# A change to a kernel

A Trainium2 kernel in raw Bass. Each change is traced through the code before it is run; then its result is given, and at the end why.

## The inputs

From the reference program:

~~~python
D_MODEL = 1024
BATCH = 1
SEQ = 256
DEPTH = 1
N_META = 16
MIX_WIDTH = D_MODEL
POOL_WIDTH = MIX_WIDTH // 2
POOL_WINDOWS = (2, 4, 8, 16)
N_POOL_GROUPS = 4
POOL_GROUP = POOL_WIDTH // N_POOL_GROUPS
GLA_HEADS = 4
GLA_VDIM = MIX_WIDTH - POOL_WIDTH
GLA_HEAD_V = GLA_VDIM // GLA_HEADS
GLA_KDIM = GLA_VDIM // 2
GLA_HEAD_K = GLA_KDIM // GLA_HEADS
GATE_RANK = 16
GATE_NORMALIZER = 16.0
CHUNK = 64
N_GROUPS = 4
EXPERTS_PER_GROUP = 4
N_EXPERTS = N_GROUPS * EXPERTS_PER_GROUP
TOP_K_IN_GROUP = 2
EXPERT_HIDDEN = D_MODEL // 4
EPS = 1e-6
IN_COLS = POOL_WIDTH + 2 * GLA_KDIM + 2 * GLA_VDIM + GATE_RANK
SPLIT_POINTS = (POOL_WIDTH,
                POOL_WIDTH + GLA_KDIM,
                POOL_WIDTH + 2 * GLA_KDIM,
                POOL_WIDTH + 2 * GLA_KDIM + GLA_VDIM,
                POOL_WIDTH + 2 * GLA_KDIM + 2 * GLA_VDIM)
DEPTH_2 = 2
GRID_W = 64
CTX_LEN = 256
HEAD_DIM = 64
MIX_WIDTH_2 = D_MODEL
A_HEADS = 6
A_KV = 2
A_WINDOW = 128
A_BLOCK = 128
def setup_inputs(seed=0):
    out = dict(first_inputs(seed))
    for name, value in second_inputs(seed + 1).items():
        if name != "x":
            out[name + "_2"] = value
    return out
def setup_inputs(seed=0):
    import zlib
    import numpy as np
    out = dict(_drawn_inputs(seed))
    spreads = {}
    factors = {'b_router_group': 6.407,
     'b_router_expert': 8.0,
     'b_ada_2': 2.781,
     'norm_ffn1_2': 8.0,
     'norm_mix_2': 8.0,
     'q_norm_glob_2': 8.0,
     'k_norm_glob_2': 8.0,
     'sink_win_2': 8.0,
     'rpb_nbr_2': 8.0,
     'norm_ffn2_2': 8.0,
     'norm_final_2': 2.821}
    for name, (base, spread) in spreads.items():
        noise = np.random.default_rng([zlib.crc32(name.encode()), seed]).standard_normal(out[name].shape)
        drawn = base * np.exp(spread * noise) if base else spread * noise
        out[name] = __import__('jax').numpy.asarray(drawn.astype(out[name].dtype))
    for name, factor in factors.items():
        out[name] = (out[name] * factor).astype(out[name].dtype)
    return out
~~~

## The kernel

This version passes the check below. Parts that the changes do not touch are left out, as marked.

~~~python
from contextlib import ExitStack
import numpy as np
import concourse.bass as bass
from concourse import mybir
ALU = mybir.AluOpType
ACT = mybir.ActivationFunctionType
F32 = mybir.dt.float32
F32R = mybir.dt.float32r
AX_X = mybir.AxisListType.X
P = 128
D = 1024
KD = D // P
N_META, SEQ, CTX = 16, 256, 256
# ... lines 14 to 30 left out
A_HEADS, B_HEADS, C_HEADS = 6, 4, 6
HEADS = A_HEADS + B_HEADS + C_HEADS
KA, VA, KB, VB, KC, VC = 8, 9, 10, 11, 12, 15
# ... lines 34 to 37 left out
UNIT = 16 * P
# ... lines 39 to 46 left out
def shape_constants():
# ... lines 48 to 64 left out
    inv = np.float32(10000.0) ** (-np.arange(n_freq, dtype=np.float32) / n_freq)
# ... lines 66 to 82 left out
        self.sem, self.base = sem, base
    def at(self, n):
        return self.base + n
# ... lines 86 to 88 left out
def program(nc, a, out):
    with ExitStack() as ctx:
# ... lines 91 to 93 left out
        def signal(role, total):
            if role not in counted:
                counted[role] = [sem(role), 0]
            s, base = counted[role]
            counted[role][1] += total
            return Signal(s, base)
# ... lines 100 to 128 left out
        root_one = sb("root_one", [P, 1])
        ident, ones_d = base[:, 0:128], base[:, 128:256]
        one, eps, rank = base[:, 256:257], base[:, 257:258], base[:, 258:262]
# ... lines 132 to 155 left out
                    ("prob", [P, 3, 4], F32), ("combT", [16, T1], F32), ("lgT", [20, T1], F32),
                    ("comb_hi", [16, T1], F32R), ("comb_lo", [16, T1], F32R), ("pick", [16, 16], F32R)])
        R3 = carve([("hf_hi", [P, FFN_F, T2], F32R), ("hf_lo", [P, FFN_F, T2], F32R)])
# ... lines 159 to 165 stand in the diff
         sT, S) = R1.values()
        oT = RG["oT"]
        hm_hi, hm_lo, comb = R2.values()
        wr, wr_hi, wr_lo, rb, lg, r4a, r4b, r4c, oh_g, r1a, r1b, r1c, pg, r16, oh1, prob, combT, lgT, comb_hi, comb_lo, pick = RR.values()
        hf_hi, hf_lo = R3.values()
        proj2, k_sw, vt, s, pT, bias_rev, att, sink, neg_sink, st = R4.values()
# ... lines 172 to 177 left out
        def streamed(name, units, groups, elems):
            u0 = sum(x["units"] for x in stream)
            g0 = sum(x["groups"] for x in stream)
            d = dict(name=name, units=units, groups=groups, elems=elems, u0=u0, g0=g0)
            stream.append(d)
            return d
        st_in1 = streamed("in1", 8, 8, UNIT)
        st_out1 = streamed("out1", 4, 4, UNIT)
        st_moe_a = streamed("moe_a", MOE_F, MOE_F, UNIT)
        st_moe_b = streamed("moe_b", 16, 8, UNIT)
        layers = []
        for l in range(2):
            layers.append(dict(
                f1a=streamed("f1a", FFN_F, FFN_F, UNIT), f1b=streamed("f1b", 16, 8, 11 * P),
                q=streamed("q", 4, 4, UNIT), kv=streamed("kv", 5, 5, UNIT), out=streamed("out", 4, 4, UNIT),
                f2a=streamed("f2a", FFN_F, FFN_F, UNIT), f2b=streamed("f2b", 16, 8, 11 * P)))
        elems_of = [x["elems"] for x in stream for _ in range(x["units"])]
        N_UNITS = len(elems_of)
# ... lines 196 to 198 left out
        hi_done = signal("hi_done", 0)
        lo_done = signal("lo_done", 0)
        unit_done = signal("unit_done", 0)
        acc_free = signal("acc_free", 0)
        ada_full = [sem("ada_full_0"), sem("ada_full_1")]
        ada_mac = signal("ada_mac", 0)
        ada_sum = signal("ada_sum", 0)
        mod_done = signal("mod_done", 0)
        dve_chain = signal("dve_chain", 0)
        act_chain = signal("act_chain", 0)
        pool_chain = signal("pool_chain", 0)
        pe_chain = signal("pe_chain", 0)
        ld_rows, ld_x, ld_ctx = sem("ld_rows"), sem("ld_x"), sem("ld_ctx")
        ld_small = sem("ld_small")
        ld_router, ld_att, ld_bias, st_out = sem("ld_router"), sem("ld_att"), sem("ld_bias"), sem("st_out")
        N_ROWS = 1 + len(VEC) + 2 + 2
        norms = []
        for name in ("mix1", "ffn1", "end1", "l0a", "l0b", "l0c", "l1a", "l1b", "l1c", "end2"):
            norms.append(dict(name=name, sq=signal("norm_sq", 8), ms=signal("norm_ms", 8), root=signal("norm_root", 1),
                              rstd=signal("norm_rstd", 1), t=signal("norm_t", 8), w=signal("norm_w", 8),
                              hi=signal("norm_hi", 0 if "end" in name else 8),
                              lo=signal("norm_lo", 0 if "end" in name else 8)))
        norm_of = {n["name"]: n for n in norms}
        def ffn_signals(n, weighted=False):
            return dict(silu=signal("silu", n), comb=signal("weighted", n if weighted else 0), hi=signal("hidden_hi", n),
                        lo=signal("hidden_lo", n))
# ... lines 225 to 228 left out
        turned = signal("turned", 12)
        rows_out = signal("rows_out", 12)
        y_ready = [signal("y_ready", 8)]
        ev = {k: sem("ev_" + k) for k in (
            "low_zero", "low_split", "low_sum", "low_out", "win_zero", "windows", "z_sum", "z_ln", "b_sum", "exps",
            "keys", "pooled_sum", "pooled_out", "chunk_turned", "chunk_rows", "scores", "scores_out", "causal",
            "o_sum", "o_out", "chunk_state", "state", "silu_r", "o_sq", "o_ms", "o_root", "r_split", "gla_out", "gla_hi", "gated", "logits", "logits_out", "logits_turned", "g_shift", "g_exp",
            "e_shift", "e_exp", "shares", "shares_turned", "shares_out", "share_sum", "share_out", "share_out_odd")}
        def row(h, m, c0, c1):
            return h[:, m, c0:c1] if isinstance(m, int) else h[:, bass.ds(m, 1), c0:c1].rearrange("p o t -> p (o t)")
# ... lines 239 to 242 left out
        for l in range(2):
            n = len(score_units(l))
            pairs = 16 if l == 0 else 8
            attn.append(dict(
                units=score_units(l), pairs=pairs, pre_sq=signal("at_pre_sq", 3), pre_pe=signal("at_pre_pe", 15),
# ... lines 248 to 254 stand in the diff
               2: [("norm", KB), ("value", VB), ("rope", 3)], 3: [("rope", 4), ("rope", KB)], 4: [("value", VC)],
               5: [("value", VC + 1), ("value", VC + 2)]}
# ... lines 257 to 261 left out
        def taken_with(tile):
            return 0 if tile < KA else (tile - KA) // 2 + 1
        def score_banks(l, i):
            return 2 * ((layers[l]["out"]["g0"] + i) % 2)
        def queries_of(t):
            return ((0, SEQ), (SEQ, T2)) if t is None else ((0, T2),)
        def pair_done(l, i):
            u = attn[l]["units"]
            return u[i][1] != 0
        def pair_index(l, i):
            return i if attn[l]["units"][i][1] is None else (8 if l == 0 else 0) + attn[l]["units"][i][0]
        def y_cols(l, i):
            c0 = SEQ if attn[l]["units"][i][1] is None else 0
            return slice(c0, c0 + 256)
        def kind(n):
            return "A" if n < A_HEADS else "B" if n < A_HEADS + B_HEADS else "C"
        def key_tile(n):
# ... lines 279 to 282 left out
            kv = n // 3 if kind(n) == "A" else (n - A_HEADS) // 2
            which = 0 if kind(n) == "A" else 1
            if HD * kv == off:
                return proj2[off:off + HD, KA if which == 0 else KB, :]
            return k_sw[off:off + HD, which, :]
        def value_cols(n, j):
            if kind(n) == "A":
                t, kv = 0, n // 3
            elif kind(n) == "B":
                t, kv = 1, (n - A_HEADS) // 2
            else:
                m = n - A_HEADS - B_HEADS
                t, kv = 2 + m // 2, m % 2
# ... lines 296 to 312 left out
        def _(sp):
# ... lines 314 to 333 left out
            def linear(stg, w, col0=0, units=None):
                wv = w.rearrange("(k p) n -> p k n", p=P)
                for i in units or range(stg["units"]):
                    def parts(r, i=i):
                        v = r.rearrange("p (k n) -> p k n", k=KD)
                        c = col0 + 2 * P * i
                        return [(v[:, 0:4, :], wv[:, 0:4, c:c + 2 * P]), (v[:, 4:8, :], wv[:, 4:8, c:c + 2 * P])]
                    unit(stg["u0"] + i, (stg["u0"] + i) % 2, parts)
# ... lines 342 to 392 left out
            for l in range(2):
# ... lines 394 to 403 left out
                sp.dma_start(att[:, :], a["att"]).then_inc(ld_att, 16)
                sp.dma_start(sink[:, :], a["sink_win_2"][l:l + 1, :].to_broadcast([P, A_HEADS])).then_inc(ld_att, 16)
# ... lines 406 to 414 left out
                linear(L["kv"], a["w_in_2"][l], D, range(3, 5))
                linear(L["out"], a["w_out_2"][l])
# ... lines 417 to 421 left out
        def _(act):
            chain = [0]
            def link(ins):
                chain[0] += 1
                ins.then_inc(act_chain.sem, 1)
                act.wait_ge(act_chain.sem, chain[0])
            def split_hi(u, slot, elems):
                if isinstance(u, int) and u >= N_UNITS:
                    return
                act.wait_ge(raw_full[slot], 32 * (u // 2) + 32 if isinstance(u, int) else u * 16 + (32 - 16 * slot))
                need(act, unit_done, u - 1)
                nc.scalar.copy(w_hi[:, slot, 0:elems], raw[:, slot, 0:elems]).then_inc(hi_done.sem, 1)
            def next_hi(stg, i, j, per=4):
                u = stg["u0"] + per * i + j + 2
                slot = (stg["u0"] + j) % 2
                if isinstance(u, int):
                    if u < N_UNITS:
                        split_hi(u, slot, elems_of[u])
                else:
                    split_hi(u, slot, stg["elems"])
# ... lines 442 to 451 left out
            def square(nm, k, slot, h, T, first=0):
                n = norm_of[nm]
# ... lines 454 to 460 stand in the diff
                    if squares and i:
                        act.wait_ge(acc_free.sem, acc_free.at(stg["g0"] + i))
# ... lines 463 to 469 stand in the diff
            def norm(nm, after, h, T, first=0, scale=None, shift=None, dest=None, splits=((0, None),), rows_squared=KD,
                     behind=None):
# ... lines 472 to 476 left out
                nc.scalar.activation(rstd[:, 0:T], ps[:, 5, 0:T], ACT.Sqrt, bias=eps).then_inc(n["root"].sem, 1)
                for k in range(KD):
# ... lines 479 to 482 left out
                    for q, (c0, c1) in enumerate(splits):
                        ins = nc.scalar.activation(o[:, c0:c1], tmp_a[:, k % 2, c0:c1], ACT.Identity, scale=scale(k, q),
                                                   bias=shift(k, q) if shift else 0.0)
                    ins.then_inc(n["w"].sem, 1)
                    if behind:
                        act.wait_ge(n["w"].sem, n["w"].at(k + 1))
                        behind(k)
            def ffn_up(stg, sig, T, n_units, hi, l, ada):
                first, per = ADA[ada] if ada else (0, 0)
                plan = ada_plan(per)
                def step(i, j, work):
# ... lines 494 to 498 left out
                    act.wait_ge(unit_done.sem, stg["u0"] + n + 1)
# ... lines 500 to 542 left out
            nc.scalar.activation(lga[:, :, :], lga[:, :, :], ACT.Ln, bias=one).then_inc(ev["z_ln"], 1)
# ... lines 544 to 546 left out
            for t in range(2):
                for c0, n in CHUNKS:
                    ins = nc.scalar.activation(kend[:, t, c0:c0 + n], lgb[:, t, c0:c0 + n], ACT.Exp, scale=-1.0,
                                               bias=lgb[:, t, c0 + n - 1:c0 + n])
# ... lines 551 to 560 left out
            for h in range(4):
                nc.scalar.activation(proj1[:, 4 + h, :], ps[:, h, 0:T1], ACT.Sqrt, scale=float(D // P),
                                     bias=eps).then_inc(ev["o_root"], 1)
# ... lines 564 to 570 left out
            nc.scalar.activation(r4b[:, :, :], r4a[:, :, :], ACT.Exp).then_inc(ev["g_exp"], 1)
            act.wait_ge(ev["e_shift"], 1)
            nc.scalar.activation(prob[:, :, :], r4c[:, :, :], ACT.Exp).then_inc(ev["e_exp"], 1)
# ... lines 574 to 579 left out
            norm("end1", end_of(st_moe_b), h1, SEQ, first=N_META, scale=lambda k, q: vec[:, fin + k:fin + k + 1], dest=h2, splits=((0, SEQ),), rows_squared=KD - 1,
                 behind=lambda k: square("l0a", k, k % 2, h2, T2))
# ... lines 582 to 586 left out
            for l in range(2):
                L, A = layers[l], attn[l]
                last = l == 1
                TQ = SEQ if last else T2
                modulated(f"l{l}a", layers[0]["f2b"] if last else st_moe_b, l, 0, T2, KD - 1 if last else KD)
                ffn_up(L["f1a"], L["sig"][0], T2, FFN_F, hf_hi, l, "l1_f1a" if last else "f1a")
                ffn_down(L["f1b"], 0, None if last else "f1b", (f"l{l}b", h2, T2))
                modulated(f"l{l}b", L["f1b"], l, 3, T2, KD - 1)
                linear(L["q"], ada=None if last else "q")
                def pre_square(t):
                    i = NORM_TILES.index(t)
                    Tn = T2 if t == KB else TQ
                    act.wait_ge(acc_free.sem, acc_free.at(L["kv"]["g0"] + taken_with(t)))
# ... lines 600 to 602 left out
                def pre_work(i):
# ... lines 604 to 606 left out
                    for x in PRE.get(i, []):
# ... lines 608 to 611 left out
                        if what == "norm":
                            Tn = T2 if t == KB else TQ
                            ins = nc.scalar.activation(tmp_b[:, NORM_TILES.index(t) % 2, 0:Tn], ps[:, pre_bank(x), 0:Tn],
                                                       ACT.Sqrt, scale=1.0 if t == KB else float(HD), bias=eps)
                        else:
                            ins = nc.scalar.copy(vt[:, V_TILES.index(t), :, :],
                                                 ps[:, pre_bank(x), :].rearrange("p (t d) -> p t d", t=4))
# ... lines 619 to 630 stand in the diff
                    j, t = A["units"][i]
                    b, x, nq = score_banks(l, i), i % 3, len(queries_of(t))
                    act.wait_ge(A["logits"].sem, A["logits"].at(i + 1))
                    if i >= 3:
                        act.wait_ge(A["turned"].sem, A["turned"].at(i - 2))
                    for h in range(2):
# ... lines 637 to 645 stand in the diff
                    nc.scalar.copy(pT[:, i % 2, 0, :], ps[:, 4, :]).then_inc(A["pt_first"].sem, 1)
                def yhi(i):
# ... lines 648 to 660 stand in the diff
                ffn_down(L["f2b"], 1, None if last else "f2b", ("end2", h2, SEQ) if last else ("l1a", h2, T2))
            fin = VEC["final2"][0]
            norm("end2", end_of(layers[1]["f2b"]), h2, SEQ, scale=lambda k, q: vec[:, fin + k:fin + k + 1], dest=h2, splits=((0, SEQ),),
                 rows_squared=KD - 1)
        @block.vector
        def _(dve):
            chain = [0]
            def link(ins):
                chain[0] += 1
                ins.then_inc(dve_chain.sem, 1)
                dve.wait_ge(dve_chain.sem, chain[0])
            tt, ts, stt = nc.vector.tensor_tensor, nc.vector.tensor_scalar, nc.vector.scalar_tensor_tensor
            def split_lo(u, slot, elems):
                dve.wait_ge(hi_done.sem, u + 1)
                tt(w_lo[:, slot, 0:elems], raw[:, slot, 0:elems], w_hi[:, slot, 0:elems].bitcast(F32),
                   ALU.subtract).then_inc(lo_done.sem, 1)
            def next_lo(stg, i, j, per=4):
                u = stg["u0"] + per * i + j + 2
                slot = (stg["u0"] + j) % 2
                if isinstance(u, int):
                    if u < N_UNITS:
                        split_lo(u, slot, elems_of[u])
                else:
                    split_lo(u, slot, stg["elems"])
            def ada_quarter(j, quarter):
                slot = quarter % 2
                dve.wait_ge(ada_full[slot], 32 * j + 16 * (quarter // 2) + 16)
                for kk in range(2):
                    k = 2 * quarter + kk
                    for v in range(2):
                        if k == 0:
                            if v == 0:
                                need(dve, ada_sum, j)
                            ins = ts(ada_acc[:, v, :], ada_w[:, slot, kk, :], sc_c[:, k, v:v + 1], None, ALU.mult)
                        else:
                            dve.wait_ge(ada_mac.sem, 16 * j + 2 * k + v - 1)
                            ins = stt(out=ada_acc[:, v, :], in0=ada_w[:, slot, kk, :], scalar=sc_c[:, k, v:v + 1],
                                      in1=ada_acc[:, v, :], op0=ALU.mult, op1=ALU.add)
                        ins.then_inc(ada_mac.sem, 1)
            def ada_out(j):
# ... lines 701 to 703 left out
                tt(mod[:, v, :], ps[:, 4, 0:2 * nj].rearrange("p (t v) -> p t v", v=2), b_ada[:, v, :],
                   ALU.add).then_inc(mod_done.sem, 1)
            def norm(nm, h, T, first=0, split=True):
                n = norm_of[nm]
                dve.wait_ge(n["root"].sem, n["root"].at(1))
                nc.vector.reciprocal(rstd[:, 0:T], rstd[:, 0:T]).then_inc(n["rstd"].sem, 1)
                dve.wait_ge(n["rstd"].sem, n["rstd"].at(1))
                def t_row(k):
                    if k >= 2:
                        dve.wait_ge(n["w"].sem, n["w"].at(k - 1))
                    tt(tmp_a[:, k % 2, 0:T], h[:, k, first:first + T], rstd[:, 0:T], ALU.mult).then_inc(n["t"].sem, 1)
# ... lines 715 to 721 left out
            def ffn_up(stg, sig, T, n_units, ada, weighted=False):
                first, per = ADA[ada] if ada else (0, 0)
                plan = ada_plan(per)
                def step(i, j, work):
# ... lines 726 to 732 left out
                    if weighted:
                        e = 2 * i + j // 2
                        ce = comb[:, e, :] if isinstance(e, int) else comb[:, bass.ds(e, 1), :].rearrange("p o t -> p (o t)")
                        tt(tmp_a[:, j % 2, 0:T], tmp_a[:, j % 2, 0:T], ce, ALU.mult).then_inc(sig["comb"].sem, 1)
                        dve.wait_ge(sig["comb"].sem, sig["comb"].at(n + 1))
                    need(dve, sig["lo"], n - 1)
                    tt(tmp_b[:, j % 2, 0:T], tmp_a[:, j % 2, 0:T], ps[:, 2 * (g % 2) + 1, 0:T], ALU.mult).then_inc(acc_free.sem, 1)
# ... lines 740 to 748 left out
                if ada and n_units % 4 == 0:
                    ada_out(first + per * nb - 1)
                for j in range(n_units % 4):
                    step(nb, j, False)
                    if j == 0 and ada:
                        ada_out(first + per * nb - 1)
            def ffn_down(stg, add, ada):
                first, per = ADA[ada] if ada else (0, 0)
                plan = ada_plan(per)
                def body(i):
                    for j in range(4):
# ... lines 760 to 763 left out
                        if j % 2:
                            m = 2 * i + j // 2
                            dve.wait_ge(unit_done.sem, stg["u0"] + 4 * i + j + 1)
                            add(m, ps[:, 2 * ((stg["g0"] + j // 2) % 2), :]).then_inc(acc_free.sem, 1)
# ... lines 768 to 771 left out
                if ada:
                    ada_out(first + per * 4 - 1)
            def add_plain(m, acc):
                return tt(row(h1, m, 0, T1), acc[:, 0:T1], row(h1, m, 0, T1), ALU.add)
            def add_gated(T):
                def add(m, acc):
                    for v in range(T // SEQ):
                        c0 = SEQ * v
                        g = gate[:, m, v:v + 1] if isinstance(m, int) else gate[:, bass.ds(m, 1), v:v + 1].rearrange("p o t -> p (o t)")
                        ins = stt(out=row(h2, m, c0, c0 + SEQ), in0=acc[:, c0:c0 + SEQ], scalar=g,
# ... lines 782 to 788 stand in the diff
                    work, complete = ada_of_unit(ada, i)
                    if complete is not None:
                        ada_out(complete)
                    u, g = stg["u0"] + i, stg["g0"] + i
                    dve.wait_ge(unit_done.sem, u + 1)
# ... lines 794 to 800 stand in the diff
            dve.wait_ge(turned.sem, turned.at(1))
            nc.vector.tensor_copy(vec[:, :], ps[:, 0, 0:VEC_ROWS]).then_inc(rows_out.sem, 1)
# ... lines 803 to 818 left out
            split_lo(0, 0, UNIT)
            split_lo(1, 1, UNIT)
# ... lines 821 to 825 left out
            linear(st_in1, to_proj1, "in1")
# ... lines 827 to 832 left out
            link(tt(win_b[:, :, 1:n], win_a[:, :, 1:n], win_a[:, :, 0:n - 1], ALU.add))
            link(tt(win_a[:, 1:4, 3:n], win_b[:, 1:4, 3:n], win_b[:, 1:4, 1:n - 2], ALU.add))
            link(tt(win_b[:, 2:4, 7:n], win_a[:, 2:4, 7:n], win_a[:, 2:4, 3:n - 4], ALU.add))
            link(tt(win_a[:, 3:4, 15:n], win_b[:, 3:4, 15:n], win_b[:, 3:4, 7:n - 8], ALU.add))
            for g, w in enumerate((win_b, win_a, win_b, win_a)):
                ins = tt(w[:, g, PAD:n], w[:, g, PAD:n], cnt[:, g, :], ALU.mult)
            link(ins)
            for g, w in enumerate((win_b, win_a, win_b, win_a)):
# ... lines 841 to 862 left out
            tt(kt[:, :, :], kt[:, :, :], proj1[:, 6:8, :], ALU.mult).then_inc(ev["keys"], 1)
# ... lines 864 to 872 left out
            for n, (c0, L) in enumerate(CHUNKS):
                dve.wait_ge(ev["scores"], n + 1)
# ... lines 875 to 898 left out
            stt(out=proj1[:, 12:16, :], in0=oT[:, :, :], scalar=vec[:, gw:gw + 1], in1=proj1[:, 12:16, :], op0=ALU.mult,
                op1=ALU.mult).then_inc(ev["gated"], 1)
            dve.wait_ge(ev["gated"], 1)
            for h in range(4):
                dve.wait_ge(ev["o_root"], h + 1)
                link(nc.vector.reciprocal(proj1[:, 4 + h, :], proj1[:, 4 + h, :]))
                tt(oT[:, h, :], proj1[:, 12 + h, :], proj1[:, 4 + h, :], ALU.mult).then_inc(ev["gla_out"], 1)
# ... lines 906 to 952 left out
            for t in range(3):
                ins = tt(r16[:, t, :].rearrange("p (g k) -> p g k", g=4),
                         oh_g[:, t, :].rearrange("p (g o) -> p g o", o=1).to_broadcast([P, 4, 4]),
                         r4a[:, t, :].rearrange("p (o k) -> p o k", o=1).to_broadcast([P, 4, 4]), ALU.mult)
# ... lines 957 to 971 left out
            def modulation(l, nw, m, after):
# ... lines 973 to 976 left out
                for v in range(2):
                    ins = stt(out=coef[:, :, v], in0=mod[:, t0 + 8:t0 + 16, v], scalar=1.0, in1=vec[:, w0:w0 + 8],
                              op0=ALU.add, op1=ALU.mult)
                link(ins)
            def gates(l, m, by):
                t0 = 72 * l + 8 * m + 16
                need(dve, mod_done, {0: 6, 3: 12, 6: 18}[m] + ADA_CHUNKS * l)
                link(ts(gate[:, :, :], mod[:, t0:t0 + 8, :], by, None, ALU.mult))
            for l in range(2):
                L, A = layers[l], attn[l]
                last = l == 1
                TQ = SEQ if last else T2
                modulation(l, "ffn1", 0, layers[0]["f2b"] if last else st_moe_b)
                norm(f"l{l}a", h2, T2)
                ffn_up(L["f1a"], L["sig"][0], T2, FFN_F, "l1_f1a" if last else "f1a")
                gates(l, 0, 0.5)
                ffn_down(L["f1b"], add_gated(T2), None if last else "f1b")
                modulation(l, "mix", 3, L["f1b"])
                norm(f"l{l}b", h2, T2)
                gates(l, 3, 1.0)
# ... lines 997 to 1002 stand in the diff
                        if what == "norm":
                            k = NORM_TILES.index(t)
                            Tn = T2 if t == KB else TQ
                            dve.wait_ge(A["pre_act"].sem, A["pre_act"].at(pre_count(("norm", "value"), n + 1)))
                            nc.vector.reciprocal(tmp_b[:, k % 2, 0:Tn], tmp_b[:, k % 2, 0:Tn]).then_inc(A["pre_inv"].sem, 1)
                            dve.wait_ge(A["pre_inv"].sem, A["pre_inv"].at(k + 1))
                            w0 = VEC["k_norm" if t == KB else "q_norm"][0] + l
                            stt(out=proj2[:, t, 0:Tn], in0=proj2[:, t, 0:Tn], scalar=vec[:, w0:w0 + 1],
                                in1=tmp_b[:, k % 2, 0:Tn], op0=ALU.mult, op1=ALU.mult).then_inc(A["normed"].sem, 1)
                        elif what == "rope":
                            dve.wait_ge(A["pre_pe"].sem, A["pre_pe"].at(n + 1))
                            tt(tmp_a[:, 0, 0:SEQ], proj2[:, t, 0:SEQ], cos, ALU.mult)
                            tt(tmp_a[:, 1, 0:SEQ], ps[:, pre_bank(x), 0:SEQ], sin, ALU.mult).then_inc(A["rot"].sem, 1)
                            dve.wait_ge(A["rot"].sem, A["rot"].at(pre_count(("rope",), n + 1)))
# ... lines 1017 to 1030 stand in the diff
                    link(nc.vector.reduce_max(top, ps[:, b:b + 2, :].rearrange("p h (q k) -> p (h q) k", q=nq), AX_X))
                    if kind(2 * j) == "A":
                        ns, sk = [v[:, 2 * j:2 * j + 2].rearrange("p (h o) -> p h o", o=1).to_broadcast([P, 2, nq])
                                  for v in (neg_sink, sink)]
                        link(stt(out=by_head(low), in0=by_head(top), scalar=-1.0, in1=ns, op0=ALU.mult, op1=ALU.min))
                        tt(by_head(shifted), by_head(low), sk, ALU.add).then_inc(A["logits"].sem, 1)
                    else:
                        ts(low, top, -1.0, None, ALU.mult).then_inc(A["logits"].sem, 1)
                def sums(i):
                    j, t = A["units"][i]
# ... lines 1041 to 1048 stand in the diff
                def ylo(i):
                    p = pair_index(l, i)
                    dve.wait_ge(A["yhi"].sem, A["yhi"].at(p + 1))
# ... lines 1052 to 1066 stand in the diff
                            m, c0 = 2 * i + t, SEQ * v
                            ins = stt(out=h2[:, m, c0:c0 + SEQ], in0=acc[:, t, c0:c0 + SEQ], scalar=gate[:, m, v:v + 1],
                                      in1=h2[:, m, c0:c0 + SEQ], op0=ALU.mult, op1=ALU.add)
                    return ins
                linear(L["out"], add_h2, None if last else "out")
                modulation(l, "ffn2", 6, L["out"])
                norm(f"l{l}c", h2, TQ)
                ffn_up(L["f2a"], L["sig"][1], TQ, FFN_F, None if last else "f2a")
                gates(l, 6, 0.5)
                ffn_down(L["f2b"], add_gated(TQ), None if last else "f2b")
# ... lines 1077 to 1081 left out
        def _(pool):
            chain = [0]
            def link(ins):
                chain[0] += 1
                ins.then_inc(pool_chain.sem, 1)
                pool.wait_ge(pool_chain.sem, chain[0])
# ... lines 1088 to 1110 left out
            for n, (c0, L) in enumerate(CHUNKS):
# ... lines 1112 to 1120 left out
            for l in range(2):
# ... lines 1122 to 1126 left out
                pool.wait_ge(ld_att, (l + 1) * 32)
                pool.wait_ge(ld_bias, (l + 1) * 16 * GRID_H * C_HEADS)
                by_head = bias_rev[:, :, :].rearrange("p q (h k) -> p (q h) k", k=SEQ)
                tt(by_head, by_head, nbr_mask.rearrange("p (o k) -> p o k", o=1).to_broadcast([P, 2 * C_HEADS, SEQ]),
                   ALU.add).then_inc(A["bias"].sem, 1)
# ... lines 1132 to 1141 stand in the diff
        @block.tensor
        def _(pe):
            mm = nc.tensor.matmul
            def turn(dst, src, n):
                return nc.tensor.transpose(dst, src, ident[0:n, 0:n])
            def products(acc, slot, cols, moving, T, first, last):
                n = len(moving)
                for i, (c, (m_hi, m_lo)) in enumerate(zip(cols, moving)):
# ... lines 1150 to 1152 left out
                    ins = mm(acc, w2, m_hi, start=False, stop=(last and i == n - 1))
# ... lines 1154 to 1180 left out
            def linear(stg, T, ready=None, squares=None, ada=None, tail=None, behind=None, i0=0):
                for i in range(i0, stg["units"]):
                    u, g = stg["u0"] + i, stg["g0"] + i
                    begin(u, g)
                    two_tiles(u, g % 2, lambda t, k: 2 * P * k + P * t, T, ready if i == 0 else None)
                    if i == 0 and tail is not None:
                        ada_sums(tail)
                    complete = ada_of_unit(ada, i)[1]
                    if complete is not None:
                        ada_sums(complete)
                    if behind:
                        behind(i)
                    if squares and i:
                        for k in (2 * i - 2, 2 * i - 1):
                            mean_square(squares, k, k % 2, T, k == 0, False)
# ... lines 1196 to 1207 left out
                    two_tiles(stg["u0"] + j, (stg["g0"] + j) % 2, lambda t, k: 8 * P * t + P * k, T,
                              ready if isinstance(i, int) and i == 0 and j == 0 else None)
# ... lines 1210 to 1297 left out
            for n, (c0, L) in enumerate(CHUNKS):
# ... lines 1299 to 1308 left out
                ins.then_inc(ev["scores"], 1)
# ... lines 1310 to 1359 left out
            for l in range(2):
                L, A = layers[l], attn[l]
                last = l == 1
# ... lines 1363 to 1368 left out
                def pre_work(i):
                    for x in PRE.get(i, []):
                        what, t = x
                        n, bank = PRE_ORDER.index(x), pre_bank(x)
                        if n == 0:
                            pe.wait_ge(ld_att, (l + 1) * 32)
# ... lines 1375 to 1379 left out
                        pe.wait_ge(acc_free.sem, acc_free.at(L["kv"]["g0"] + taken_with(t)))
# ... lines 1381 to 1392 left out
                linear(L["kv"], T2, tail=None if last else 15, behind=pre_work)
                N = len(A["units"])
                def ready_for(i):
                    j, t = A["units"][i]
# ... lines 1397 to 1402 left out
                    if i < 2:
                        pe.wait_ge(acc_free.sem, acc_free.at(L["kv"]["g0"] + 4 + i))
                def scores(i):
                    j, t = A["units"][i]
                    b = score_banks(l, i)
                    ready_for(i)
                    if i >= 2:
                        pe.wait_ge(A["exped"].sem, A["exped"].at(i - 1))
                    edged = t is not None and kind(2 * j) != "B"
                    if t is None:
                        for q in range(2):
                            for h in range(2):
                                off, c = HD * h, SEQ + P * q
                                ins = mm(ps[:, b + h, SEQ * q:SEQ * q + SEQ], proj2[off:off + HD, j, c:c + P],
                                         key_tile(2 * j + h)[:, SEQ:T2], start=True, stop=True)
                    else:
                        for h in range(2):
                            off, c = HD * h, P * t
                            ins = mm(ps[:, b + h, :], proj2[off:off + HD, j, c:c + P], key_tile(2 * j + h), start=True,
                                     stop=not edged)
                        if kind(2 * j) == "C":
                            pe.wait_ge(A["bias"].sem, A["bias"].at(1))
                        for h in range(2 if edged else 0):
                            if kind(2 * j) == "A":
                                c0 = P * (1 - t)
                                ins = mm(ps[:, b + h, c0:c0 + P], ident, win_edge[t], start=False, stop=True)
                            else:
                                m = 2 * j + h - A_HEADS - B_HEADS
                                ins = mm(ps[:, b + h, 0:SEQ], mirror, bias_rev[:, t, SEQ * m:SEQ * m + SEQ], start=False, stop=True)
# ... lines 1432 to 1437 stand in the diff
                            done = A["pt_second" if h else "pt_first"]
                            pe.wait_ge(done.sem, done.at(i))
                        if t is None:
                            for k in range(2):
                                for q in range(2):
                                    ins = turn(ps[:, 4 + h, SEQ * k + P * q:SEQ * k + P * q + P],
                                               s[:, x, h, SEQ * q + P * k:SEQ * q + P * k + P], P)
                        else:
                            for k in range(4):
                                ins = turn(ps[:, 4 + h, P * k:P * k + P], s[:, x, h, P * k:P * k + P], P)
                    ins.then_inc(A["turned"].sem, 1)
                def values(i):
                    j, t = A["units"][i]
                    p, x = pair_index(l, i), i % 2
                    pe.wait_ge(A["pt_first"].sem, A["pt_first"].at(i + 1))
                    pe.wait_ge(A["pt_second"].sem, A["pt_second"].at(i + 1))
                    if p >= 2 and t != 1:
                        pe.wait_ge(A["ylo"].sem, A["ylo"].at(p - 1))
                    n, k0, c0 = (SEQ, 2, 0) if t is None else (P, 0, P * t)
                    kts = T2 // n
                    for k in range(kts):
                        for h in range(2):
                            ins = mm(ps[HD * h:HD * h + HD, 6 + p % 2, c0:c0 + n], value_cols(2 * j + h, k0 + k),
                                     pT[:, x, h, n * k:n * k + n], start=(k == 0), stop=(k == kts - 1))
                    if pair_done(l, i):
                        ins.then_inc(A["o"].sem, 1)
                u_out, g_out = L["out"]["u0"], L["out"]["g0"]
                def open_out(k0, k1):
                    for k in range(k0, k1):
                        if k == 0:
                            begin(u_out, g_out)
                            pe.wait_ge(A["exped"].sem, A["exped"].at(N - 1))
                        pe.wait_ge(A["ylo"].sem, A["ylo"].at(A["pairs"] - KD + k + 1))
                        for t in range(2):
                            ins = products(ps[:, 2 * (g_out % 2) + t, 0:TQ], u_out % 2, [2 * P * k + P * t],
                                           rows_of(u_hi, u_lo, k, 1, TQ), TQ, k == 0, k == KD - 1)
                    if k1 == KD:
# ... lines 1475 to 1483 stand in the diff
                        open_out(0, 2)
                    if i == N + 1:
# ... lines 1486 to 1495 stand in the diff
                ffn_up(L["f2a"], TQ, FFN_F, norm_of[f"l{l}c"]["lo"], None if last else "f2a")
                ffn_down(L["f2b"], L["sig"][1], TQ, 11, hf_hi, hf_lo, FFN_F, None if last else "f2b",
                         "end2" if last else "l1a", TQ)
# ... lines 1499 to 1542 left out
~~~

## The check

Each version is built for the chip and then run in the instruction-level simulator with its race detector on. The run must end, and the outputs must be finite and agree with the reference within bounds. A version can fail by a data race, a semaphore race, a deadlock, NaN or inf, wrong values, a read of memory that it has not written, or a refusal by the build. The simulator fills memory that was never written with NaN and refuses most reads of bytes that still belong to an earlier tile.

## Change 1, to the kernel above

~~~diff
--- before.py
+++ after.py
@@ -159,7 +159,7 @@
         R4 = carve([("proj2", [P, PROJ2, T2], F32), ("k_sw", [P, 2, T2], F32), ("vt", [P, 5, 4, P], F32),
                     ("s", [P, 3, 2, T2], F32), ("pT", [P, 2, 2, T2], F32), ("bias_rev", [P, 2, C_HEADS * SEQ], F32),
                     ("att", [P, 1408], F32), ("sink", [P, A_HEADS], F32), ("neg_sink", [P, A_HEADS], F32),
-                    ("st", [P, 3, 4, 4], F32)])
+                    ("st", [P, 4, 4, 4], F32)])
         RO = carve([("o_rows", [P, 2, D], F32)])
         x_rows, meta_rows, ctx_rows, vec_rows, bada_rows = R0.values()
         (proj1, glr_raw, glr_hi, glr_lo, glr, wgu, win_a, win_b, cnt, poolw, lga, lgb, qz, kt, kend, v_tok, k_tok,
@@ -248,7 +248,7 @@
                 pre_act=signal("at_pre_act", 8), pre_inv=signal("at_pre_inv", 3), normed=signal("at_normed", 3),
                 rot=signal("at_rotated", 7), roped=signal("at_roped", 7), k_sw=signal("at_k_sw", 2),
                 bias=signal("at_bias", 1), scores=signal("at_scores", n), logits=signal("at_logits", n),
-                exped=signal("at_exped", n), inv=signal("at_inv", n), probs=signal("at_probs", n),
+                exped=signal("at_exped", n), inv=signal("at_inv", n), halved=signal("at_first_probs", n), probs=signal("at_probs", n),
                 turned=signal("at_turned", n), pt_first=signal("at_pt_first", n), pt_second=signal("at_pt_second", n),
                 o=signal("at_o", pairs), yhi=signal("at_yhi", pairs), ylo=signal("at_ylo", pairs)))
         PRE = {0: [("rope", 0), ("rope", 1), ("rope", 2)], 1: [("norm", 3), ("norm", 4), ("value", VA), ("rope", KA)],
@@ -454,7 +454,7 @@
                 if not isinstance(k, int) or k >= 2:
                     act.wait_ge(n["ms"].sem, n["ms"].at(k - 1))
                 nc.scalar.activation(tmp_b[:, slot, 0:T], row(h, k, first, first + T), ACT.Square).then_inc(n["sq"].sem, 1)
-            def linear(stg, squares=None, ada=None, behind=None):
+            def linear(stg, squares=None, ada=None, behind=None, keep_last=False):
                 for i in range(stg["units"]):
                     for c, quarter in ada_of_unit(ada, i)[0]:
                         ada_load(0, c, quarter)
@@ -463,7 +463,7 @@
                         for k in (2 * i - 2, 2 * i - 1):
                             square(squares[0], k, k % 2, *squares[1:])
                     u = stg["u0"] + i + 2
-                    if u < N_UNITS:
+                    if u < N_UNITS and not (keep_last and i == stg["units"] - 1):
                         split_hi(u, u % 2, elems_of[u])
                     if behind:
                         behind(i)
@@ -619,12 +619,14 @@
                         ins.then_inc(A["pre_act"].sem, 1)
                     if i == 1:
                         pre_square(KB)
-                    if i in (2, 4):
-                        w, t = ((0, KA), (1, KB))[i // 2 - 1]
+                    if i in (2, 3):
+                        w, t = ((0, KA), (1, KB))[i - 2]
                         act.wait_ge(A["roped"].sem, A["roped"].at(4 if i == 2 else 7))
                         nc.scalar.copy(k_sw[0:HD, w, :], proj2[HD:P, t, :])
                         nc.scalar.copy(k_sw[HD:P, w, :], proj2[0:HD, t, :]).then_inc(A["k_sw"].sem, 1)
-                linear(L["kv"], behind=pre_work)
+                    if i == 3:
+                        nc.scalar.activation(root_one[:, :], one, ACT.Exp)
+                linear(L["kv"], behind=pre_work, keep_last=True)
                 pre_work(5)
                 N = len(A["units"])
                 def exps(i):
@@ -637,9 +639,9 @@
                         for q, (c0, c1) in enumerate(queries_of(t)):
                             e = h * nq + q
                             ins = nc.scalar.activation(s[:, x, h, c0:c1], ps[:, b + h, c0:c1], ACT.Exp,
-                                                       bias=st[:, x, 1, e:e + 1], accum_out=st[:, x, 2, e:e + 1])
+                                                       bias=st[:, i % 4, 1, e:e + 1], accum_out=st[:, i % 4, 2, e:e + 1])
                     if kind(2 * j) == "A":
-                        ins = nc.scalar.activation(st[:, x, 3, 0:2 * nq], st[:, x, 3, 0:2 * nq], ACT.Exp)
+                        ins = nc.scalar.activation(st[:, i % 4, 3, 0:2 * nq], st[:, i % 4, 3, 0:2 * nq], ACT.Exp)
                     ins.then_inc(A["exped"].sem, 1)
                 def outs(i):
                     act.wait_ge(A["turned"].sem, A["turned"].at(i + 1))
@@ -648,13 +650,16 @@
                     p = pair_index(l, i)
                     act.wait_ge(A["o"].sem, A["o"].at(p + 1))
                     nc.scalar.copy(u_hi[:, A["units"][i][0], y_cols(l, i)], ps[:, 6 + p % 2, 0:256]).then_inc(A["yhi"].sem, 1)
-                for i in range(N + 3):
+                for i in range(N + 4):
                     if i < N:
                         exps(i)
-                    if 2 <= i < N + 2:
-                        outs(i - 2)
-                    if i >= 3 and pair_done(l, i - 3):
-                        yhi(i - 3)
+                    if i == 1:
+                        u = L["out"]["u0"] + 1
+                        split_hi(u, u % 2, UNIT)
+                    if 3 <= i < N + 3:
+                        outs(i - 3)
+                    if i >= 4 and pair_done(l, i - 4):
+                        yhi(i - 4)
                 linear(L["out"], (f"l{l}c", h2, TQ), ada=None if last else "out")
                 modulated(f"l{l}c", L["out"], l, 6, TQ, KD - 2)
                 ffn_up(L["f2a"], L["sig"][1], TQ, FFN_F, hf_hi, 1, None if last else "f2a")
@@ -782,7 +787,7 @@
                                   in1=row(h2, m, c0, c0 + SEQ), op0=ALU.mult, op1=ALU.add)
                     return ins
                 return add
-            def linear(stg, take, ada=None, tail=None, behind=None):
+            def linear(stg, take, ada=None, tail=None, behind=None, keep_last=False):
                 for i in range(stg["units"]):
                     if i == 0 and tail is not None:
                         ada_out(tail)
@@ -794,7 +799,7 @@
                     take(i, ps[:, 2 * (g % 2):2 * (g % 2) + 2, :]).then_inc(acc_free.sem, 1)
                     for c, quarter in work:
                         ada_quarter(c, quarter)
-                    if u + 2 < N_UNITS:
+                    if u + 2 < N_UNITS and not (keep_last and i == stg["units"] - 1):
                         split_lo(u + 2, u % 2, elems_of[u + 2])
                     if behind:
                         behind(i)
@@ -997,6 +1002,9 @@
                 linear(L["q"], lambda i, acc: ts(proj2[:, 2 * i:2 * i + 2, 0:TQ], acc[:, :, 0:TQ], HD ** -0.5, None, ALU.mult),
                        None if last else "q")
                 def pre_work(i):
+                    if i == 0:
+                        dve.wait_ge(ld_att, (l + 1) * 32)
+                        link(ts(neg_sink[:, :], sink[:, :], -1.0, None, ALU.mult))
                     for x in PRE.get(i, []):
                         what, t = x
                         n = PRE_ORDER.index(x)
@@ -1017,14 +1025,12 @@
                             tt(proj2[:, t, 0:SEQ], tmp_a[:, 0, 0:SEQ], tmp_a[:, 1, 0:SEQ], ALU.add).then_inc(A["roped"].sem, 1)
                             dve.wait_ge(A["roped"].sem, A["roped"].at(pre_count(("rope",), n + 1)))
                 linear(L["kv"], lambda i, acc: nc.vector.tensor_copy(proj2[:, 8 + 2 * i:10 + 2 * i, :], acc),
-                       tail=None if last else 15, behind=pre_work)
+                       tail=None if last else 15, behind=pre_work, keep_last=True)
                 N = len(A["units"])
-                dve.wait_ge(ld_att, (l + 1) * 32)
-                link(ts(neg_sink[:, :], sink[:, :], -1.0, None, ALU.mult))
                 def logits(i):
                     j, t = A["units"][i]
                     b, x, nq = score_banks(l, i), i % 3, len(queries_of(t))
-                    top, low, shifted = st[:, x, 0, 0:2 * nq], st[:, x, 1, 0:2 * nq], st[:, x, 3, 0:2 * nq]
+                    top, low, shifted = st[:, i % 4, 0, 0:2 * nq], st[:, i % 4, 1, 0:2 * nq], st[:, i % 4, 3, 0:2 * nq]
                     def by_head(v):
                         return v.rearrange("p (h q) -> p h q", h=2)
                     dve.wait_ge(A["scores"].sem, A["scores"].at(i + 1))
@@ -1041,8 +1047,12 @@
                     x, n = i % 3, 2 * len(queries_of(t))
                     dve.wait_ge(A["exped"].sem, A["exped"].at(i + 1))
                     if kind(2 * j) == "A":
-                        link(tt(st[:, x, 2, 0:n], st[:, x, 2, 0:n], st[:, x, 3, 0:n], ALU.add))
-                    nc.vector.reciprocal(st[:, x, 0, 0:n], st[:, x, 2, 0:n]).then_inc(A["inv"].sem, 1)
+                        link(tt(st[:, i % 4, 2, 0:n], st[:, i % 4, 2, 0:n], st[:, i % 4, 3, 0:n], ALU.add))
+                    nc.vector.reciprocal(st[:, i % 4, 0, 0:n], st[:, i % 4, 2, 0:n]).then_inc(A["inv"].sem, 1)
+                    dve.wait_ge(A["inv"].sem, A["inv"].at(i + 1))
+                    for q, (c0, c1) in enumerate(queries_of(t)):
+                        ins = ts(s[:, x, 0, c0:c1], s[:, x, 0, c0:c1], st[:, i % 4, 0, q:q + 1], None, ALU.mult)
+                    ins.then_inc(A["halved"].sem, 1)
                 def outs(i):
                     dve.wait_ge(A["turned"].sem, A["turned"].at(i + 1))
                     nc.vector.tensor_copy(pT[:, i % 2, 1, :], ps[:, 5, :]).then_inc(A["pt_second"].sem, 1)
@@ -1052,15 +1062,18 @@
                     j = A["units"][i][0]
                     tt(u_lo[:, j, y_cols(l, i)], ps[:, 6 + p % 2, 0:256], u_hi[:, j, y_cols(l, i)].bitcast(F32),
                        ALU.subtract).then_inc(A["ylo"].sem, 1)
-                for i in range(N + 3):
+                for i in range(N + 4):
                     if i < N:
                         logits(i)
                     if 1 <= i < N + 1:
                         sums(i - 1)
-                    if 2 <= i < N + 2:
-                        outs(i - 2)
-                    if i >= 3 and pair_done(l, i - 3):
-                        ylo(i - 3)
+                    if i == 2:
+                        u = L["out"]["u0"] + 1
+                        split_lo(u, u % 2, UNIT)
+                    if 3 <= i < N + 3:
+                        outs(i - 3)
+                    if i >= 4 and pair_done(l, i - 4):
+                        ylo(i - 4)
                 def add_h2(i, acc):
                     for t in range(2):
                         for v in range(TQ // SEQ):
@@ -1132,10 +1145,8 @@
                 for i, (j, t) in enumerate(A["units"]):
                     x, nq = i % 3, len(queries_of(t))
                     pool.wait_ge(A["inv"].sem, A["inv"].at(i + 1))
-                    for h in range(2):
-                        for q, (c0, c1) in enumerate(queries_of(t)):
-                            e = h * nq + q
-                            ins = nc.gpsimd.tensor_scalar(s[:, x, h, c0:c1], s[:, x, h, c0:c1], st[:, x, 0, e:e + 1], None, ALU.mult)
+                    for q, (c0, c1) in enumerate(queries_of(t)):
+                        ins = nc.gpsimd.tensor_scalar(s[:, x, 1, c0:c1], s[:, x, 1, c0:c1], st[:, i % 4, 0, nq + q:nq + q + 1], None, ALU.mult)
                     ins.then_inc(A["probs"].sem, 1)
                 norm(f"l{l}c", TQ)
                 ffn_up(layers[l]["sig"][1], TQ, FFN_F, hf_hi, hf_lo)
@@ -1432,6 +1443,7 @@
                     ins.then_inc(A["scores"].sem, 1)
                 def turns(i):
                     t, x = A["units"][i][1], i % 3
+                    pe.wait_ge(A["halved"].sem, A["halved"].at(i + 1))
                     pe.wait_ge(A["probs"].sem, A["probs"].at(i + 1))
                     for h in range(2):
                         if i >= 1:
@@ -1475,9 +1487,10 @@
                         ins.then_inc(unit_done.sem, 1)
                 scores(0)
                 pre_work(5)
+                scores(1)
+                scores(2)
                 pe.wait_ge(A["pre_act"].sem, A["pre_act"].at(8))
-                scores(1)
-                for i in range(2, N + 3):
+                for i in range(3, N + 4):
                     if i < N:
                         scores(i)
                     if i == N:
@@ -1486,10 +1499,10 @@
                         open_out(2, 4)
                     if i == N + 2:
                         open_out(4, 6)
-                    if i < N + 2:
-                        turns(i - 2)
-                    if i >= 3:
-                        values(i - 3)
+                    if i < N + 3:
+                        turns(i - 3)
+                    if i >= 4:
+                        values(i - 4)
                 open_out(6, KD)
                 linear(L["out"], TQ, squares=f"l{l}c", ada=None if last else "out", i0=1)
                 norm(f"l{l}c", TQ, KD - 2)
~~~

### Trace

1. The hunks in order.
- `st` goes from 3 to 4 slots.
- A new role `halved` is added.
- ACT `linear` gains `keep_last`.
- The KB half of `k_sw` moves from ACT `pre_work(4)` to `pre_work(3)`, with a one-column Exp into `root_one`.
- `exps` uses `st[:, i % 4]`.
- ACT `outs` and `yhi` run one trip later, and `split_hi` of `out.u0+1` moves to trip 1.
- DVE `linear` gains `keep_last`, and `neg_sink` moves to `pre_work(0)`.
- `sums` scales `s[:, x, 0]`. DVE `split_lo` moves to trip 2, and DVE `outs`/`ylo` run later.
- Pool scales only `s[:, x, 1]`.
- PE `turns` waits on `halved`, scores run three ahead, and the `pre_act` wait follows `scores(2)`.

2. `st` has 4 rows of 4 columns per slot, and 2*nq is at most 4, so every index fits. Growth is 64 bytes per partition. The carve limit is in lines left out, and the growth is small.

3. Can `logits(i)` overwrite `st[i%4,0]` while Pool still reads it for unit i-4? For i=4, `logits(4)` waits for `scores` 5. On PE, `scores(4)` is in trip 4, behind `turns(0)` of trip 3, which waits `halved.at(1)` and `probs.at(1)`. Pool's read of slot 0 is therefore over. For i=23 the same chain gives `turns(19)` in trip 22 before `scores(23)`. DVE's own scalar read is covered by `halved`. The accumulator column 2 is written by `exps(i)` after `logits(i)`, and `sums(i-4)` precedes that on DVE with its result already awaited. Four slots match the new depth.

4. `s` still has three slots: is that enough at depth three? `exps(3)` writes slot 0 and waits `A["turned"].at(i - 2)` = 1, so `turns(0)` has finished reading. `turns(0)` itself waited on both scalers. In a middle trip, `exps(10)` waits for 8, covering units 0 to 7, and unit 7 holds slot 1 as unit 10 does. No overlap remains.

5. That wait raises a deadlock question. PE trip 3 is `scores(3)`, `turns(0)`. `scores(3)` waits `exped.at(2)`, given by `exps(1)`. `turns(0)` waits `halved` 1, given in DVE trip 1 after `logits(1)`. Then `exps(3)` can run. In trip i, `turns(i-3)` needs the copies of unit i-4, made in ACT and DVE trip i-1. ACT there first passes `exps(i-1)`, needing `turns(i-4)` from PE trip i-1. DVE first passes `logits(i-1)` and `sums(i-2)`, needing only `scores(i-1)` and `exps(i-2)`. All producers lie earlier, so the cycle does not close.

6. The split between the scalers: DVE writes `s[:, x, 0, c0:c1]` with scalar column q, Pool writes half 1 with column `nq+q`. These equal the old `e = h * nq + q`. For nq=2 the columns are 0,1 and 2,3; for nq=1 they are 0 and 1. DVE waits `inv.at(i+1)` after the reciprocal, which meets the Trainium skill's Vector engine page warning that a same-engine read of a fresh `[P,1]` scalar needs a semaphore. Pool waits the same `inv`, which follows `exped`. All operands are SBUF, legal for GpSimd. `halved` is incremented once per unit, n in all, as declared.

7. PSUM banks 4 and 5: `turns(i)` waits for the copies of unit i-1. `pT[i%2]` is rewritten by `outs(i)` after `turned` i+1. `turns(i)` is in PE trip i+3 and `values(i-2)` in trip i+2. The Trainium skill's TensorE page states that matmuls complete in program order, so the old pT readers are done.

8. Moving the `pre_act.at(8)` wait: `scores` writes only `score_banks`, banks 0 to 3, and `turns(0)` and `values(0)` stay behind the wait. `scores(1)` waits for the fifth take through `at(g0+4+1)`. `scores(2)` waits `exped` 1; ACT reaches `exps(0)` after its `pre_work(5)`, whose source matmuls PE issued before `scores(1)`. `pre_bank` itself is left out. The retained bank waits inside PE `pre_work` are unchanged, and ACT's last value copies precede `exps(0)` in its order. Scores 2 reads keys already shuffled: j=2 is heads 4 and 5, using KA.

9. Does ACT `pre_work(3)` hang on `roped.at(7)`? `PRE` gives ropes 3 in trip 0, 1 in trip 1, 1 in trip 2 and 2 in trip 3, total 7. DVE makes the last in its `pre_work(3)`, after `split_lo` that needs ACT's trip 3 `split_hi`, issued before `behind`. PE `behind(3)` precedes unit 4. The KB norm was served in ACT trip 2. The wait is met without unit 4.

10. `root_one` is `[P, 1]` and is written from `one`; its other users are left out. It takes exp(1), finite, and the printed code reads it nowhere.

11. `neg_sink` now follows `ld_att` in DVE `pre_work(0)`. PE waits the same count at n == 0, and DVE's `link` makes the result awaited. Layer 0's readers of `neg_sink` are DVE's own, long awaited through `logits`. It is written before `logits(0)`.

12. `keep_last` skips u = kv.u0+4+2 = out.u0+1, exactly the unit split later. ACT trip 1 waits raw and `unit_done` u-1, meaning kv unit 4. DVE trip 2 waits `hi_done` u+1. No other split intervenes, so the order of counts holds. The first reader is PE `linear(L["out"], ..., i0=1)`, after the loop. `open_out` uses out.u0, split at kv trip 3, in the other slot. For SP, only the third-next load on that slot waits on this split.

13. Tail, l=0, N=24. Trip 24 `open_out(0,2)` waits `exped.at(23)`, freeing the even score banks, and `ylo` 9 and 10, units 9 and 11. Trip 25 needs units 13 and 15. Trip 26 needs unit 19, whose values ran in PE trip 23 and whose ylo runs in DVE trip 23. Trip 27 does `turns(24)`? The guard `i < N + 3` stops at i=26, `turns(23)`; trip 27 has only `values(23)`. `open_out(6, KD)` then needs units 21 and 23, and DVE trip 27 gives ylo 23. ACT and DVE loops also end at trip 27. For l=1, N=16 is even and pairs 0 to 7 fall alike.

14. `values` waits `ylo.at(p-1)`: for a context unit i' that is ylo(i'-2), DVE trip i'+2, while values are in PE trip i'+4. Banks 6 and 7 are free in time.

15. Weighing: no fault was met. The riskiest access is the rewrite of `s` slot i%3 at the deeper pipeline, closed by `act.wait_ge(A["turned"].sem, A["turned"].at(i - 2))`; the `st` reuse is closed by `turns` waiting on `probs` before the next `scores`. Hidden carve and bank lines leave a modest doubt. The forecast is a pass.

Verdict before the run: it passes the check (chance of passing: 87 in 100).

### Result

The version passed the check. It also gave the right result on a Trainium2 chip.

## Why change 1 passed

A near version failed with a data race:

~~~text
RaceCondition: Single-core race (core 0)
WRITE(st_110) without proper synchronization with prior op READ(st_110) which is Pool instruction #105, but this WRITE is only synchronized with Pool instructions through #103.
Prior Instruction I-7555 :  PL TensorScalarPtr wait:S[at_inv]>=1 out=[dt.float32@s_104_set+512:[[3072, 128], [1, 256]]] in=[dt.float32@s_104_set+512:[[3072, 128], [1, 256]], dt.float32@st_110_set+2:[[48, 128], [1, 1]]] op0=AluOpType.mult reverse0=False op1=AluOpType.bypass reverse1=False apply_transpose=False is_tensor_scalar_addr=False is_scalar_tensor_tensor=False is_tensor_tensor_scan=False negate_second_output=False 
[cut]
~~~

From that version to this one (the hunks that bear on the fault; one other is left out):

~~~diff
--- before.py
+++ after.py
@@ -160,5 +160,5 @@
                     ("s", [P, 3, 2, T2], F32), ("pT", [P, 2, 2, T2], F32), ("bias_rev", [P, 2, C_HEADS * SEQ], F32),
                     ("att", [P, 1408], F32), ("sink", [P, A_HEADS], F32), ("neg_sink", [P, A_HEADS], F32),
-                    ("st", [P, 3, 4, 4], F32)])
+                    ("st", [P, 4, 4, 4], F32)])
         RO = carve([("o_rows", [P, 2, D], F32)])
         x_rows, meta_rows, ctx_rows, vec_rows, bada_rows = R0.values()
@@ -1031,5 +1031,5 @@
                     j, t = A["units"][i]
                     b, x, nq = score_banks(l, i), i % 3, len(queries_of(t))
-                    top, low, shifted = st[:, x, 0, 0:2 * nq], st[:, x, 1, 0:2 * nq], st[:, x, 3, 0:2 * nq]
+                    top, low, shifted = st[:, i % 4, 0, 0:2 * nq], st[:, i % 4, 1, 0:2 * nq], st[:, i % 4, 3, 0:2 * nq]
                     def by_head(v):
                         return v.rearrange("p (h q) -> p h q", h=2)
@@ -1048,9 +1048,9 @@
                     dve.wait_ge(A["exped"].sem, A["exped"].at(i + 1))
                     if kind(2 * j) == "A":
-                        link(tt(st[:, x, 2, 0:n], st[:, x, 2, 0:n], st[:, x, 3, 0:n], ALU.add))
-                    nc.vector.reciprocal(st[:, x, 0, 0:n], st[:, x, 2, 0:n]).then_inc(A["inv"].sem, 1)
+                        link(tt(st[:, i % 4, 2, 0:n], st[:, i % 4, 2, 0:n], st[:, i % 4, 3, 0:n], ALU.add))
+                    nc.vector.reciprocal(st[:, i % 4, 0, 0:n], st[:, i % 4, 2, 0:n]).then_inc(A["inv"].sem, 1)
                     dve.wait_ge(A["inv"].sem, A["inv"].at(i + 1))
                     for q, (c0, c1) in enumerate(queries_of(t)):
-                        ins = ts(s[:, x, 0, c0:c1], s[:, x, 0, c0:c1], st[:, x, 0, q:q + 1], None, ALU.mult)
+                        ins = ts(s[:, x, 0, c0:c1], s[:, x, 0, c0:c1], st[:, i % 4, 0, q:q + 1], None, ALU.mult)
                     ins.then_inc(A["halved"].sem, 1)
                 def outs(i):
@@ -1147,5 +1147,5 @@
                     pool.wait_ge(A["inv"].sem, A["inv"].at(i + 1))
                     for q, (c0, c1) in enumerate(queries_of(t)):
-                        ins = nc.gpsimd.tensor_scalar(s[:, x, 1, c0:c1], s[:, x, 1, c0:c1], st[:, x, 0, nq + q:nq + q + 1], None, ALU.mult)
+                        ins = nc.gpsimd.tensor_scalar(s[:, x, 1, c0:c1], s[:, x, 1, c0:c1], st[:, i % 4, 0, nq + q:nq + q + 1], None, ALU.mult)
                     ins.then_inc(A["probs"].sem, 1)
                 norm(f"l{l}c", TQ)
~~~

The easiest break is the reuse of `st` now that scores run three units ahead. In PE trip i, `scores(i)` stands before `turns(i-3)`, so `logits(3)` can start once `scores(3)` ends, before `turns(0)` has waited on `probs`. With `i % 4`, unit 3 has its own slot. Slot 0 is next written by `logits(4)`, whose scores PE issues after `turns(0)` passed `pe.wait_ge(A["probs"].sem, A["probs"].at(i + 1))`.

The near version kept slot `x = i % 3`. Its message names a Pool multiply with `wait:S[at_inv]>=1`, which is unit 0. It reads `st_110_set+2`, the column `nq + q` for nq = 2, q = 0; the partition step of 48 matches `[P, 3, 4, 4]`. The WRITE is not named; it is likely the `reduce_max` into `top` of `logits(3)`. DVE's own multiply and reciprocal of unit 0 do not order it after Pool's read.

Before the change, trip 2 ran `scores(2)` then `turns(0)`, ahead of `scores(3)`, so three slots sufficed. `s` may keep three, because `exps(i)` waits `turned.at(i - 2)`. The rule comes from the code's waits, and the message confirms it: a slot may be rewritten only behind a wait that covers Pool's last read.

The trace in hindsight. The forecast was right. Step 3 decided it: it traced `probs` through `turns(i-4)` to `scores(i)` and found that four slots match the new depth. Step 15 put `s` first and `st` second, though the near run broke on `st`.

Step 12 is false in "only the third-next load on that slot waits on this split": the slot is `u % 2`, so the very next load there, unit `out.u0+3`, reuses the raw bytes; the SP waits are left out.

Steps 8, 13 and 14 rest on the omitted `score_units`; "j=2 is heads 4 and 5" was taken for layer 0 only. The omitted `pre_bank`, carve limit, SP order and users of `root_one` were open doubts; the pass in the simulator settles them there, and the right chip result supports it.

To carry over. When a software pipeline is deepened by a unit, recount the slots of each small side buffer against its slowest reader on another engine, using the order of the calls inside one trip, and not only the large buffer that has its own wait.
